# A change to a kernel

A Trainium2 kernel in Tile. Each change is traced through the code before it is run; then its result is given, and at the end why.

## The inputs

From the reference program:

~~~python
D_MODEL = 2048
BATCH = 1
SEQ = 256
DEPTH = 1
HEAD_DIM = 64
N_NSA_HEADS = D_MODEL // (2 * HEAD_DIM)
N_NSA_KV = N_NSA_HEADS // 4
NSA_HPG = N_NSA_HEADS // N_NSA_KV
N_SB_HEADS = D_MODEL // (4 * HEAD_DIM)
N_FOX_HEADS = D_MODEL // (4 * HEAD_DIM)
MIX_WIDTH = (N_NSA_HEADS + N_SB_HEADS + N_FOX_HEADS) * HEAD_DIM
CMP_LEN = 32
CMP_STRIDE = 16
SLC_LEN = 64
SLC_TOPK = 8
WINDOW = 512
Q_BLOCK = 128
N_GROUPS = 4
EXPERTS_PER_GROUP = 4
N_EXPERTS = N_GROUPS * EXPERTS_PER_GROUP
INNER_TOPK = 2
D_FF_EXPERT = D_MODEL // 8
ALPHA = (2 * DEPTH) ** 0.25
BETA_INIT = (8 * DEPTH) ** -0.25
EPS = 1e-5
NEG_BIG = -1e30
SEL_BONUS = 1e6
NSA_Q_W = N_NSA_HEADS * HEAD_DIM
NSA_KV_W = N_NSA_KV * HEAD_DIM
SB_W = N_SB_HEADS * HEAD_DIM
FOX_W = N_FOX_HEADS * HEAD_DIM
PROJ_SIZES = (NSA_Q_W, NSA_KV_W, NSA_KV_W, NSA_KV_W, NSA_KV_W, NSA_KV_W, NSA_KV_W, 3 * N_NSA_HEADS, SB_W, SB_W, SB_W, FOX_W, FOX_W, FOX_W, N_FOX_HEADS)
V_PARTS = (2, 4, 6, 10, 13)
F32 = jnp.float32
~~~

The reference program's inputs, by name, type and shape:

~~~text
x: float32 [1, 256, 2048]
w_in: float32 [1, 2048, 5688]
cmp_pos_k: float32 [1, 32, 64]
cmp_w1_k: float32 [1, 32, 64, 64]
cmp_w2_k: float32 [1, 64, 64]
cmp_pos_v: float32 [1, 32, 64]
cmp_w1_v: float32 [1, 32, 64, 64]
cmp_w2_v: float32 [1, 64, 64]
fox_forget_bias: float32 [1, 8]
norm_nsa: float32 [1, 1024]
norm_sb: float32 [1, 512]
norm_fox: float32 [1, 512]
w_out: float32 [1, 2048, 2048]
ln1_g: float32 [1, 2048]
ln1_b: float32 [1, 2048]
router_group_w: float32 [1, 2048, 4]
router_group_b: float32 [1, 4]
router_expert_w: float32 [1, 2048, 16]
router_expert_b: float32 [1, 16]
expert_w_gate: float32 [1, 16, 2048, 256]
expert_w_up: float32 [1, 16, 2048, 256]
expert_w_down: float32 [1, 16, 256, 2048]
ln2_g: float32 [1, 2048]
ln2_b: float32 [1, 2048]
~~~

## The kernel

This version passes the check below. Parts that the changes do not touch are left out, as marked.

~~~python
from contextlib import ExitStack
import numpy as np
import concourse.bacc as bacc
import concourse.bass as bass
import concourse.tile as tile
from concourse import mybir
from concourse._compat import with_exitstack
from concourse.bass_utils import run_bass_kernel_spmd
from concourse.masks import make_identity
F32 = mybir.dt.float32
F32R = mybir.dt.float32r
I32 = mybir.dt.int32
U32 = mybir.dt.uint32
AF = mybir.ActivationFunctionType
ALU = mybir.AluOpType
AX = mybir.AxisListType
PSUM = bass.MemoryType.PSUM
DRAM = bass.MemoryType.DRAM
P = 128
T = 256
D = 2048
KT = D // P
HD = 64
NCMP = 15
NG = 4
EPG = 4
DFF = 256
ALPHA = 2.0 ** 0.25
EPS = 1e-5
FAR = 1e33
NEG = -1e30
SLOPE = [float(np.float32(2.0 ** (-8.0 * i / 16.0))) for i in range(1, 17)]
# ... lines 33 to 37 left out
):
    nc = tc.nc
    V, A, G, PE = nc.vector, nc.scalar, nc.gpsimd, nc.tensor
    cst = ctx.enter_context(tc.tile_pool(name="cst", bufs=1))
    wp = ctx.enter_context(tc.tile_pool(name="wp", bufs=3))
    dram = ctx.enter_context(tc.tile_pool(name="dram", bufs=1, space=DRAM))
    ring = ["w"]
    slots = {"w": lambda: wp.tile([P, 2048], F32, name="raw", bufs=5)}
    nld = [0]
    def new_slot():
        raw = slots[ring[nld[0] % len(ring)]]()
        nld[0] += 1
        return raw
    class Piece:
        def __init__(self, src, shape, eng=None, parts=1):
            self.src, self.a, self.b, self.eng = src, shape[0], shape[1], eng
            self.v = new_slot()[:, :self.a * self.b].rearrange("p (a b) -> p a b", a=self.a)
            self.halves = []
            if parts == 1:
                nc.sync.dma_start(self.v, src)
        def load(self, i):
            m = slice(i * self.a // 2, (i + 1) * self.a // 2)
            nc.sync.dma_start(self.v[:, m, :], self.src[:, m, :])
        def split(self):
            i, m = len(self.halves), self.a // 2
            n = m * self.b
            hi = wp.tile([P, 1024], F32R, name="hi", bufs=4)
            lo = wp.tile([P, 1024], F32R, name="lo", bufs=4)
            r = lambda t: t[:, :n].rearrange("p (a b) -> p a b", a=m)
            v = self.v[:, i * m:i * m + m, :]
            A.activation(r(hi), v, AF.Copy)
            (self.eng or V).tensor_tensor(r(lo), v, r(hi).bitcast(F32), op=ALU.subtract)
            self.halves.append((r(hi), r(lo)))
        def __getitem__(self, i):
            m = self.a // 2
            while len(self.halves) <= i // m:
                self.split()
            h, l = self.halves[i // m]
            return h[:, i % m, :], l[:, i % m, :]
    early = []
    def piece(src, shape):
        return early.pop(0) if early else Piece(src, shape)
    A.preload_act_table_set("natural_log_exp_and_others")
    ident = cst.tile([P, P], F32, name="ident")
    make_identity(nc, ident)
    ones = cst.tile([P, P], F32, name="ones")
    V.memset(ones, 1.0)
    epsc = cst.tile([P, 1], F32, name="epsc")
    V.memset(epsc, EPS)
    big = ctx.enter_context(tc.tile_pool(name="big", bufs=1))
    hi_t = big.tile([P, KT * T], F32R, name="hi_t")
    lo_t = big.tile([P, KT * T], F32R, name="lo_t")
    full = big.tile([P, KT * T], F32, name="full")
    by_k = lambda t: t.rearrange("p (k n) -> p k n", k=KT)
    by_t = lambda t: t.rearrange("p (t n) -> p t n", t=2)
    psp = ctx.enter_context(tc.tile_pool(name="psp", bufs=2, space=PSUM))
    def ps_proj():
        return psp.tile([P, 512], F32, name="pj", bufs=2)
    def ps_s():
        return psp.tile([P, 512], F32, name="s", bufs=3)
    def ps_t():
        return psp.tile([P, 512], F32, name="t", bufs=2)
    def ps_o():
        return psp.tile([P, 512], F32, name="o", bufs=1)
    pe_order = ctx.enter_context(ExitStack())
    pe_order.enter_context(tc.manual_schedule(engines={mybir.EngineType.PE}))
    steps = []
    now = [0]
    def later(delay, *fns, front=False):
        new = [(now[0] + delay + i, fn) for i, fn in enumerate(fns)]
        at = 0 if front else len(steps)
        steps[at:at] = new
    def tick():
        now[0] += 1
        if steps and steps[0][0] <= now[0]:
            steps.pop(0)[1]()
    def flush():
        while steps:
            steps.pop(0)[1]()
    yT, yTh, yTl = by_k(full), by_k(hi_t), by_k(lo_t)
    def mix(mm, t, kq, w, k4s=range(4)):
        for k4 in k4s:
            k = kq * 4 + k4
            h, l = w[k4]
            ts = slice(t * P, t * P + P)
            PE.matmul(mm[t], yTh[:, k, ts], h, start=k == 0, stop=False)
            PE.matmul(mm[t], yTl[:, k, ts], h, start=False, stop=False)
            PE.matmul(mm[t], yTh[:, k, ts], l, start=False, stop=k == KT - 1)
            tick()
    with tc.tile_pool(name="pa", bufs=1) as pa, \
# ... lines 128 to 130 left out
        def mm_T(o, w, k):
            h, l = w[k]
            PE.matmul(o, h, xh[:, k, :], start=k == 0, stop=False)
            PE.matmul(o, h, xl[:, k, :], start=False, stop=False)
            PE.matmul(o, l, xh[:, k, :], start=False, stop=k == KT - 1)
        def proj_T(src=None, n=P, bank=None):
            if src is None:
                src = wt[nt[0]]
                nt[0] += 1
            w = piece(src, (KT, n))
            o = (bank or ps_proj)()[0:n, 0:T]
            for k in range(KT):
                mm_T(o, w, k)
                if k % 2:
                    tick()
            return o
# ... lines 147 to 163 left out
        def whole(gen):
            for _ in gen:
                pass
# ... lines 167 to 176 left out
        for q in range(4):
            w2[q % 2].split()
            ks_, src = slice(q * 4, q * 4 + 4), xs[q // 2][:, (q % 2) * 4:(q % 2) * 4 + 4, :]
            A.activation(xh[:, ks_, :], src, AF.Copy)
            V.tensor_tensor(xl[:, ks_, :], src, xh[:, ks_, :], op=ALU.subtract)
            for j, k0 in (((0, q * 4),) if q % 2 == 0 else ((1, q * 4 - 4), (0, q * 4), (1, q * 4))):
                for k in range(k0, k0 + 4):
                    mm_T(first_two[j], w2[j], k)
        pq = ctxa.enter_context(ExitStack())
        pq_ = pq.enter_context(tc.tile_pool(name="pq", bufs=1))
# ... lines 187 to 189 left out
        blkm = pa.tile([P, 8], F32, name="blkm")
        V.memset(blkm, 1.0)
        G.affine_select(out=blkm, in_=blkm, pattern=[[-16, 8]], base=0, channel_multiplier=1,
                        compare_op=ALU.is_ge, fill=0.0)
        G.affine_select(out=blkm, in_=blkm, pattern=[[16, 8]], base=15, channel_multiplier=-1,
                        compare_op=ALU.is_ge, fill=0.0)
        w2k = pa.tile([HD, 2, HD], F32, name="w2k")
        w2v = pa.tile([HD, HD], F32, name="w2v")
        KC = pa.tile([P, 2, 2, 16], F32, name="KC")
        V.memset(KC, 0.0)
        VZ = pa.tile([P, 2, 8, HD], F32, name="VZ")
        def cmp_inputs(kv):
            w1t = pq_.tile([P, 16, HD], F32, name="w1t", bufs=2)
            nc.sync.dma_start(w1t, w1[kv])
            ks = pq_.tile([P, 5, T], F32, name="ks", bufs=2)
            G.memset(ks[:, 4, :], 0.0)
            G.memset(ks[HD:P, 0:4, T - 1:T], 0.0)
            post = pq_.tile([P, 16], F32, name="post", bufs=2)
            nc.sync.dma_start(post, pos[kv])
            G.tensor_copy(ks[:, 4, 0:32:2], post)
            return w1t, ks
        def cmp_store(ks, c, o):
            ga, gb = 2 * c, 2 * c + 1
            A.activation(ks[0:64, ga, :], o[0:64, :], AF.Copy)
            V.tensor_copy(ks[64:128, ga, 0:T - 1], o[0:64, 1:T])
            A.activation(ks[0:64, gb, :], o[64:128, :], AF.Copy)
            V.tensor_copy(ks[64:128, gb, 0:T - 1], o[64:128, 1:T])
        def cmp_hidden(w1t, ks):
# ... lines 218 to 220 left out
            hb = pq_.tile([HD, 1], F32, name="hb")
            V.tensor_copy(hb, hp[0:HD, 60:61])
            hx = pq_.tile([HD, 64], F32, name="hx")
# ... lines 224 to 226 left out
            u = pq_.tile([HD, 64], F32, name="u")
# ... lines 228 to 235 left out
            hg = pq_.tile([HD, 4, 16], F32, name="hg")
            V.tensor_tensor(hg.rearrange("p g n -> p (g n)"), u, hx, op=ALU.mult)
            return hg
        def cmp_keys(hg):
            kp = ps_s()
            PE.matmul(kp[:, 0:64], w2k.rearrange("p a b -> p (a b)"), hg.rearrange("p g n -> p (g n)"),
                      start=True, stop=True)
            kpv = kp[:, 0:64].rearrange("p (gp hf n) -> p gp hf n", gp=2, hf=2)
            V.tensor_copy(KC[0:64, :, 0, 0:NCMP], kpv[0:64, :, 0, 0:NCMP])
            V.tensor_copy(KC[64:128, :, 1, 0:NCMP], kpv[64:128, :, 1, 0:NCMP])
        def cmp_values(hg):
            hr = pq_.tile([HD, 4, 8, 16], F32, name="hr")
# ... lines 248 to 275 left out
        sm = pq_.tile([P, T], F32, name="sm")
        V.tensor_copy(sm[0:72, :], so)
        gt = pa.tile([P, 2, 48], F32, name="gt")
        gtf = gt.rearrange("p a b -> p (a b)")
        gtv = gt.rearrange("p t (g h j) -> p g t h j", g=4, h=4)
        def gates_turn():
            gps = ps_t()
            for t in range(2):
                PE.transpose(gps[:, t * 48:t * 48 + 48], sm[0:48, t * P:t * P + P], ident[0:48, 0:48])
            V.tensor_scalar(gtf, gps[:, 0:96], -1.0, 80.0, op0=ALU.mult, op1=ALU.min)
            A.activation(gtf, gtf, AF.Exp)
            V.tensor_scalar(gtf, gtf, 1.0, None, op0=ALU.add)
            V.reciprocal(gtf, gtf)
        fb = pa.tile([P, 1], F32, name="fb")
        nc.sync.dma_start(fb[64:72, :], foxb)
        ff = slice(64, 72)
        lf = pq_.tile([P, T], F32, name="lf")
        lx = pq_.tile([P, T], F32, name="lx")
        V.tensor_scalar(lx[ff], sm[ff], fb[ff], None, op0=ALU.add)
        A.activation(lf[ff], lx[ff], AF.Abs)
        A.activation(lf[ff], lf[ff], AF.Exp, scale=-1.0)
        A.activation(lf[ff], lf[ff], AF.Ln, bias=1.0)
        V.scalar_tensor_tensor(lf[ff], lx[ff], 0.0, lf[ff], op0=ALU.min, op1=ALU.subtract)
        onesr = pq_.tile([P, T], F32, name="onesr")
        V.memset(onesr[ff], 1.0)
        cT = pq_.tile([P, T], F32, name="cT")
        V.tensor_tensor_scan(cT[ff], onesr[ff], lf[ff], 0.0, ALU.mult, ALU.add)
        cq = pa.tile([P, 2, 8], F32, name="cq")
        cd = dram.tile([8, T], F32, name="cd")
        nc.scalar.dma_start(cd, cT[ff])
        def decay_turn():
            cps = ps_t()
            for t in range(2):
                PE.transpose(cps[:, t * 8:t * 8 + 8], cT[ff, t * P:t * P + P], ident[ff, 64:72])
            V.tensor_copy(cq.rearrange("p a b -> p (a b)"), cps[:, 0:16])
        dist = pa.tile([P, 384], F32, name="dist")
        idist = pq_.tile([P, 384], I32, name="idist")
# ... lines 313 to 315 left out
        G.affine_select(out=dist[:, 0:128], in_=dist[:, 0:128], pattern=[[-1, 128]], base=0,
                        channel_multiplier=1, compare_op=ALU.is_ge, fill=FAR)
        G.affine_select(out=dist[:, 128:384], in_=dist[:, 128:384], pattern=[[-1, 256]], base=128,
                        channel_multiplier=1, compare_op=ALU.is_ge, fill=FAR)
        idc = pq_.tile([P, 2, 16], I32, name="idc")
        G.iota(idc, pattern=[[128, 2], [-16, 16]], base=-31, channel_multiplier=1)
        dc = pa.tile([P, 2, 16], F32, name="dc")
        G.tensor_copy(dc, idc)
        G.affine_select(out=dc, in_=dc, pattern=[[128, 2], [-16, 16]], base=-31,
                        channel_multiplier=1, compare_op=ALU.is_ge, fill=FAR)
        G.memset(dc[:, :, 15:16], FAR)
        bc = pa.tile([P, 2, 16, 16], F32, name="bc")
# ... lines 328 to 333 left out
        rowok = pa.tile([P, 2], F32, name="rowok")
        V.memset(rowok, 1.0)
        G.affine_select(out=rowok, in_=rowok, pattern=[[128, 2]], base=-31, channel_multiplier=1,
                        compare_op=ALU.is_ge, fill=0.0)
        halves = ((slice(0, 64), slice(64, 128)), (slice(64, 128), slice(0, 64)))
        def split_q(o, q):
            for half, (own, oth) in enumerate(halves):
                A.activation(q[own, half, :], o[own, :], AF.Copy, scale=0.125)
            for half, (own, oth) in enumerate(halves):
                V.scalar_tensor_tensor(q[oth, half, :], o[own, :], 0.125, q[own, half, :].bitcast(F32),
                                       op0=ALU.mult, op1=ALU.subtract)
        def split_k(o, kh, kl):
            for half, (own, oth) in enumerate(halves):
                A.activation(kh[own, half, :], o[own, :], AF.Copy)
                A.activation(kh[oth, half, :], o[own, :], AF.Copy)
            for half, (own, oth) in enumerate(halves):
                for to in (own, oth):
                    V.tensor_tensor(kl[to, half, :], o[own, :], kh[own, half, :].bitcast(F32), op=ALU.subtract)
        def scores(out, q, kh, kl):
            PE.matmul(out, q, kh, start=True, stop=False)
            PE.matmul(out, q, kl, start=False, stop=True)
        def keys():
            kk = pa.tile([P, 1024], F32R, name="kk", bufs=4)
            return kk
        q2s = {}
        qT = yT[:, 8:16, :]
        pcT = pa.tile([P, 2, T], F32, name="pcT")
        def proj_q(c):
            o = proj_T()
            A.activation(qT[:, c, :], o, AF.Copy, scale=0.125)
            q2s[c] = pa.tile([P, 2, T], F32R, name="q2", bufs=5)
            split_q(o, q2s[c])
        def compressed(gp):
# ... lines 367 to 371 left out
            pc = pa.tile([P, 2, 8, 16], F32, name="pc")
            m16 = pa.tile([P, 2, 8], F32, name="m16")
            s16 = pa.tile([P, 2, 8], F32, name="s16")
            V.tensor_tensor(pc, scv, bc[:, :, gp * 8:gp * 8 + 8, :], op=ALU.add)
            V.tensor_reduce(m16, pc, axis=AX.X, op=ALU.max)
            V.tensor_tensor(pc, pc, m16[:, :, :, None].to_broadcast([P, 2, 8, 16]), op=ALU.subtract)
            A.activation(pc, pc, AF.Exp)
            V.tensor_reduce(s16, pc, axis=AX.X, op=ALU.add)
# ... lines 380 to 385 left out
            def turn():
                pcp = ps_t()
                for t in range(2):
                    PE.transpose(pcp[:, t * P:t * P + P], pc[:, t].rearrange("p s n -> p (s n)"), ident)
                V.tensor_copy(pcT[:, gp, :], pcp[:, 0:T])
# ... lines 391 to 398 left out
        lnc = pq_.tile([P, 2, KT], F32, name="lnc")
        nc.sync.dma_start(lnc, ln1c)
        rwt = pq_.tile([P, KT, 32], F32, name="rwt")
        nc.sync.dma_start(rwt, rw)
        rbt = pq_.tile([P, 20], F32, name="rbt")
        nc.sync.dma_start(rbt, rb.to_broadcast([P, 20]))
        gw = cst.tile([P, KT, 32], F32, name="gw")
        bw = pq_.tile([P, KT, 32], F32, name="bw")
        V.tensor_tensor(gw, rwt, lnc[:, 0, :][:, :, None].to_broadcast([P, KT, 32]), op=ALU.mult)
        V.tensor_tensor(bw, rwt, lnc[:, 1, :][:, :, None].to_broadcast([P, KT, 32]), op=ALU.mult)
        crow = pq_.tile([P, 2, 32], F32, name="crow")
        V.tensor_reduce(crow[:, 0, :], gw.rearrange("p k e -> p e k"), axis=AX.X, op=ALU.add)
        V.tensor_reduce(crow[:, 1, :], bw.rearrange("p k e -> p e k"), axis=AX.X, op=ALU.add)
        cc = cst.tile([P, 2, 20], F32, name="cc")
        def router_sums():
            cps = ps_t()
            PE.matmul(cps[:, 0:64], ones, crow.rearrange("p a b -> p (a b)"), start=True, stop=True)
            V.tensor_copy(cc[:, 0, :], cps[:, 0:20])
            V.tensor_tensor(cc[:, 1, :], cps[:, 32:52], rbt, op=ALU.add)
        later(1, router_sums)
        rank = cst.tile([P, 16], F32, name="rank")
        ranki = pq_.tile([P, 16], I32, name="ranki")
        G.iota(ranki, pattern=[[-1, 16]], base=16, channel_multiplier=0)
        G.tensor_copy(rank, ranki)
        ut = cst.tile([P, P], F32, name="ut")
        G.affine_select(out=ut, in_=ones, pattern=[[1, P]], base=0, channel_multiplier=-1,
                        compare_op=ALU.is_gt, fill=0.0)
        sif = cst.tile([P, P], F32, name="sif")
        sii = pq_.tile([P, P], I32, name="sii")
        G.iota(sii, pattern=[[1, P]], base=1, channel_multiplier=0)
        G.tensor_copy(sif, sii)
        info = cst.tile([P, 2, 20], F32, name="info")
        tidi = pq_.tile([P, 2], I32, name="tidi")
        G.iota(tidi, pattern=[[128, 2]], base=1, channel_multiplier=1)
        G.tensor_copy(info[:, :, 16], tidi)
        G.memset(info[:, :, 17:20], 0.0)
        KW = [[keys().rearrange("p (a b n) -> p a b n", a=2, b=2) for _ in range(2)] for gp in range(2)]
# ... lines 436 to 438 left out
        flush()
        pq.close()
        pw = ctxa.enter_context(tc.tile_pool(name="pw", bufs=2))
        SVW = pw.tile([P, 2, 512], F32, name="VV")
        whole(proj_N(0, SVW))
        gain = pa.tile([P, KT], F32, name="gain")
        nc.sync.dma_start(gain, gains)
        def store_y(c, o, ssq, first):
            A.activation(yT[:, c, :], o, AF.Copy)
            if first:
                A.activation(ssq, o, AF.Square)
            else:
                sq = pw.tile([P, T], F32, name="sq")
                A.activation(sq, o, AF.Square)
                G.tensor_tensor(ssq, ssq, sq, op=ALU.add)
        def finish_group(c0, c1, ssq, split=False):
            ps = ps_t()
            PE.matmul(ps[:, :T], ones, ssq, start=True, stop=True)
            rs = pw.tile([P, T], F32, name="rs", bufs=1)
            A.activation(rs, ps[:, :T], AF.Ln, bias=epsc, scale=1.0 / ((c1 - c0) * P))
            A.activation(rs, rs, AF.Exp, scale=-0.5)
            for c in range(c0, c1):
                V.scalar_tensor_tensor(yT[:, c, :], yT[:, c, :], gain[:, c:c + 1], rs, op0=ALU.mult, op1=ALU.mult)
                if split:
                    split_y(c, c + 1)
        def split_y(c0, c1):
            for c in range(c0, c1):
                A.activation(yTh[:, c, :], yT[:, c, :], AF.Copy)
                V.tensor_tensor(yTl[:, c, :], yT[:, c, :], yTh[:, c, :], op=ALU.subtract)
        def transposes(blocks, k):
            tp = ps_t()
            for j, b in enumerate(blocks):
                PE.transpose(tp[:, j * P:j * P + P], b, ident)
            pt = pw.tile([P, 384], F32, name="pt", bufs=4)
            if k % 2 == 0:
                A.activation(pt, tp[:, 0:384], AF.Copy)
            else:
                V.tensor_copy(pt, tp[:, 0:384])
            return pt
        ssq_n = pw.tile([P, T], F32, name="ssq")
        SBV = pw.tile([P, 2, 512], F32, name="VV")
        sbv = proj_N(1, SBV)
        def nsa(c):
# ... lines 482 to 489 left out
            mx = pw.tile([P, 2, 2, 2], F32, name="mx")
            sm8 = pw.tile([P, 2, 2, 2], F32, name="sm8")
            prs = []
            for half in range(2):
                head = (gp * 2 + half) * 4 + h
                bias = pw.tile([P, 384], F32, name="bias")
                G.tensor_scalar(bias, dist, -SLOPE[head], None, op0=ALU.mult)
                pr = pw.tile([P, 2, 384], F32, name="bg", bufs=5)
# ... lines 498 to 516 left out
            def turn(half, br):
                pts[half, br] = transposes([prs[half][:, br, j * P:j * P + P] for j in range(3)], br)
# ... lines 519 to 549 left out
        def pair_inputs():
            kk = keys().rearrange("p (a b n) -> p a b n", a=2, b=2)
            kh, kl = kk[:, 0], kk[:, 1]
            split_k(proj_T(bank=ps_s), kh, kl)
            q = pa.tile([P, 2, T], F32R, name="q2", bufs=5)
            split_q(proj_T(), q)
            return q, kh, kl
        def pair_scores(q, kh, kl):
            s0, s1 = ps_s(), ps_s()
            for t, s in enumerate((s0, s1)):
                for half in range(2):
                    scores(s[:, half * T:half * T + T], q[:, half, t * P:t * P + P], kh[:, half, :], kl[:, half, :])
            return s0.rearrange("p (a b) -> p a b", a=2)[:, :, 0:P], s1
        def pair_values(blocks, vt, p, c, ssq, delay, finish):
            pts, ob = [], []
            def turn(half):
                pts.append(transposes(blocks[half], half))
            def values(half):
                if not ob:
                    ob.append(ps_o()[:, :T])
                oh, pt = ob[0][half * 64:half * 64 + 64, :], pts[half]
                vc = slice((2 * p + half) * HD, (2 * p + half + 1) * HD)
                PE.matmul(oh, vt[:, 0, vc], pt[:, 0:T], start=True, stop=False)
                PE.matmul(oh[:, P:T], vt[:, 1, vc], pt[:, T:T + P], start=False, stop=True)
                if half == 1:
                    store_y(c, ob[0], ssq, p == 0)
                    if p == 3:
                        later(5, finish, front=True)
            later(delay, lambda: turn(0), lambda: turn(1), lambda: values(0), lambda: values(1))
        seg = pa.tile([P, 768], F32, name="seg")
# ... lines 580 to 582 left out
        ssq_s = pw.tile([P, T], F32, name="ssq")
        d0 = lambda t: t[:, 0:256].rearrange("p (a b) -> p a b", a=2)
        def stick(p, *qk):
            s0, s1 = pair_scores(*qk)
            e = pw.tile([P, 768], F32, name="bg", bufs=5)
# ... lines 588 to 591 left out
            sp = pw.tile([P, 768], F32, name="bg", bufs=5)
# ... lines 593 to 595 left out
            for dd in (d0, d1):
                G.affine_select(out=dd(sp), in_=dd(sp), pattern=[[0, 2], [-1, P]], base=0, channel_multiplier=1,
                                compare_op=ALU.is_gt, fill=0.0)
            V.tensor_tensor_scan(sp[:, ::-1], seg[:, ::-1], sp[:, ::-1], 0.0, ALU.mult, ALU.add)
            V.tensor_tensor(d0(e), s0, d0(sp), op=ALU.subtract)
            V.tensor_tensor(e[:, 256:768], s1, sp[:, 256:768], op=ALU.subtract)
            for dd in (d0, d1):
                G.affine_select(out=dd(e), in_=dd(e), pattern=[[0, 2], [-1, P]], base=0, channel_multiplier=1,
                                compare_op=ALU.is_gt, fill=NEG)
            A.activation(e, e, AF.Exp)
            blocks = [[e[:, half * P:half * P + P], e[:, 256 + half * T:256 + half * T + P],
# ... lines 607 to 611 left out
        FV = pw.tile([P, 2, 512], F32, name="VV")
        whole(proj_N(2, FV))
        ssq_f = pw.tile([P, T], F32, name="ssq")
        def forget_bias(p):
            cb = pw.tile([P, 2, T], F32, name="cb")
            nc.scalar.dma_start(cb, cd[2 * p:2 * p + 2, :][None, :, :].to_broadcast([P, 2, T]))
            fbias = pw.tile([P, 2, 384], F32, name="bg", bufs=5)
            for half in range(2):
                hd = 2 * p + half
                for t in range(2):
                    w = P * (t + 1)
                    G.tensor_scalar(fbias[:, half, t * P:t * P + w], cb[:, half, 0:w], -1.0, cq[:, t, hd:hd + 1],
                                    op0=ALU.mult, op1=ALU.add)
            for sl in (slice(0, P), slice(T, T + P)):
                G.affine_select(out=fbias[:, :, sl], in_=fbias[:, :, sl], pattern=[[0, 2], [-1, P]], base=0,
                                channel_multiplier=1, compare_op=ALU.is_ge, fill=NEG)
            return fbias
        def finish_last():
            finish_group(12, 16, ssq_f, split=True)
        def forget(p, fbias, *qk):
            s0, s1 = pair_scores(*qk)
            mx = pw.tile([P, 2, 2], F32, name="fmx")
            sm4 = pw.tile([P, 2, 2], F32, name="fsm")
            pr = pw.tile([P, 2, 384], F32, name="bg", bufs=5)
            for half in range(2):
                for t in range(2):
                    ks_ = slice(0, 128) if t == 0 else slice(128, 384)
                    sin = s0[:, half, :] if t == 0 else s1[:, half * T:half * T + T]
                    V.tensor_tensor_reduce(pr[:, half, ks_], sin, fbias[:, half, ks_], -1.0, 3e38, ALU.add, ALU.min,
                                           mx[:, half, t:t + 1])
                    A.activation(pr[:, half, ks_], pr[:, half, ks_], AF.Exp, bias=mx[:, half, t:t + 1],
                                 scale=-1.0, accum_out=sm4[:, half, t:t + 1])
            V.reciprocal(sm4, sm4)
            for t in range(2):
                ks_ = slice(0, 128) if t == 0 else slice(128, 384)
                w = 128 if t == 0 else 256
                V.tensor_tensor(pr[:, :, ks_], pr[:, :, ks_], sm4[:, :, t:t + 1].to_broadcast([P, 2, w]), op=ALU.mult)
            blocks = [[pr[:, half, j * P:j * P + P] for j in range(3)] for half in range(2)]
            pair_values(blocks, FV, p, 12 + p, ssq_f, 8, finish_last)
        for p in range(4):
            fbias = forget_bias(p)
            qk = pair_inputs()
            if p < 3:
                later(6 if p < 2 else 8, lambda p=p, b=fbias, qk=qk: forget(p, b, *qk), front=True)
        flush()
        split_y(0, 4)
        forget(3, fbias, *qk)
        split_y(4, 12)
        mm0 = [ps_proj(), ps_proj()]
        for kq in range(4):
            w = piece(wo[0, kq], (4, 512))
            if kq == 3:
                flush()
            for t in range(2):
                mix(mm0, t, kq, w)
    rt = ctx.enter_context(tc.tile_pool(name="rt", bufs=1))
    sidx = rt.tile([P, 5], U32, name="sidx")
    gsl = rt.tile([P, 5, 20], F32, name="gsl")
    flagi = rt.tile([P, 1], I32, name="flagi")
    govi = rt.tile([P, 1], I32, name="govi")
    xgp = ctx.enter_context(tc.tile_pool(name="xgp", bufs=1))
    xgh = xgp.tile([P, KT, T], F32R, name="xgh")
    xgl = xgp.tile([P, KT, T], F32R, name="xgl")
    lng = xgp.tile([P, D], F32, name="lng")
    lnb = xgp.tile([P, D], F32, name="lnb")
    S = xgp.tile([P, 2, 5, P], F32R, name="S")
    rawb = ctx.enter_context(tc.tile_pool(name="rawb", bufs=3))
    slots["r"] = lambda: rawb.tile([P, 2048], F32, name="raw")
    slots["F"] = lambda: by_t(full)[:, 0, :]
    slots["f"] = lambda: by_t(full)[:, 1, :]
    ring[:] = "wrrrwwww"
    nld[0] = 0
    def norm_rows(src):
        for i, t_ in enumerate((lng, lnb)):
            nc.scalar.dma_start(t_[0:1, :], src[i:i + 1, :])
            G.partition_broadcast(t_, t_[0:1, :], channels=P)
    x1h, x1l = by_t(hi_t), by_t(lo_t)
    def gather(g0, g1, k0, k1, pin=True, act_lo=()):
        w = (g1 - g0) * P
        for k in range(k0, k1, 2):
            for src, dst, e in ((x1h, xgh, 0), (x1l, xgl, 1)):
                ps = (ps_proj if e == 0 else ps_t)()
                for j in range(2):
                    for t in range(2):
                        m = PE.matmul(ps[:, j * w:j * w + w], src[:, t, (k + j) * P:(k + j + 1) * P],
                                      S[:, t, g0:g1, :], start=t == 0, stop=t == 1)
                        if pin:
                            tc.keep_in_program_order(m)
                d = dst[:, k:k + 2, 0:w]
                pv = ps[:, 0:2 * w].rearrange("p (a b) -> p a b", a=2)
                if e == 0 or k in act_lo:
                    A.activation(d, pv, AF.Copy)
                else:
                    V.tensor_copy(d, pv)
    def down_psum():
        return [ps_s(), ps_s(), ps_s(), ps_o()]
    def residual(dps, gi, c):
        cs = slice(c * 512, c * 512 + 512)
        for t in range(2):
            PE.matmul(dps[c], S[:, t, gi, :], x1h[:, t, cs], start=t == 0, stop=False)
            PE.matmul(dps[c], S[:, t, gi, :], x1l[:, t, cs], start=False, stop=False)
    with tc.tile_pool(name="pb", bufs=1) as pb, \
            tc.tile_pool(name="pb2", bufs=2) as pb2:
        norm_rows(ln1r)
        vt = by_t(full)
        xv = x.rearrange("(t p) d -> p t d", p=P)
        bst = pb.tile([P, 2, 4, 6], F32, name="bst")
        lgp = [ps_s(), ps_o()]
        mv = pb.tile([P, 2, 2], F32, name="mv")
        rstd = pb.tile([P, 2], F32, name="rstd")
        nmr = pb.tile([P, 2], F32, name="nmr")
        L = pb.tile([P, 2, 20], F32, name="L")
        def row_sums(mm, t, c):
            cs = slice(c * 512, c * 512 + 512)
            V.scalar_tensor_tensor(vt[:, t, cs], vt[:, t, cs], ALPHA, mm[t], op0=ALU.mult, op1=ALU.add)
            V.bn_stats(bst[:, t, c, :], vt[:, t, cs])
        def row_turn(t, c):
            tp = ps_t()
            for j in range(4):
                PE.transpose(tp[:, j * P:j * P + P], vt[:, t, c * 512 + j * P:c * 512 + j * P + P], ident)
            return tp
        def row_copy(tp):
            vT = pb2.tile([P, 4, P], F32, name="vT")
            A.activation(vT.rearrange("p a b -> p (a b)"), tp, AF.Copy)
            return vT
        def row_logits(vT, t, c):
            for j in range(4):
                PE.matmul(lgp[t][:, 0:20], vT[:, j, :], gw[:, c * 4 + j, 0:20],
                          start=c + j == 0, stop=c + j == 6)
        def row_stats(t):
            V.bn_aggr(mv[:, t, :], bst[:, t, :, :])
            A.activation(rstd[:, t:t + 1], mv[:, t, 1:2], AF.Ln, bias=epsc)
            A.activation(rstd[:, t:t + 1], rstd[:, t:t + 1], AF.Exp, scale=-0.5)
        def row_shift(t):
            V.scalar_tensor_tensor(nmr[:, t:t + 1], mv[:, t, 0:1], -1.0, rstd[:, t:t + 1], op0=ALU.mult, op1=ALU.mult)
        def logits(t):
            V.scalar_tensor_tensor(L[:, t, :], cc[:, 0, :], nmr[:, t:t + 1], cc[:, 1, :], op0=ALU.mult, op1=ALU.add)
            V.scalar_tensor_tensor(L[:, t, :], lgp[t][:, 0:20], rstd[:, t:t + 1], L[:, t, :], op0=ALU.mult, op1=ALU.add)
        def n_norm(t, c):
            vv = vt[:, t, c * 512:c * 512 + 512]
            A.activation(vv, vv, AF.Identity, bias=nmr[:, t:t + 1], scale=rstd[:, t:t + 1])
        def n_gain(t, c):
            cs = slice(c * 512, c * 512 + 512)
            V.tensor_tensor(vt[:, t, cs], vt[:, t, cs], lng[:, cs], op=ALU.mult)
        def n_bias(t, c, eng=G):
            cs = slice(c * 512, c * 512 + 512)
            eng.tensor_tensor(vt[:, t, cs], vt[:, t, cs], lnb[:, cs], op=ALU.add)
        def n_hi(t, c):
            cs = slice(c * 512, c * 512 + 512)
            A.activation(x1h[:, t, cs], vt[:, t, cs], AF.Copy)
        def n_lo(t, c):
            cs = slice(c * 512, c * 512 + 512)
            V.tensor_tensor(x1l[:, t, cs], vt[:, t, cs], x1h[:, t, cs], op=ALU.subtract)
        def load_x(c):
            cs = slice(c * 512, c * 512 + 512)
            nc.sync.dma_start(vt[:, :, cs], xv[:, :, cs])
        def rows_done(mm, c):
            tps = {}
            def logit(t):
                row_logits(row_copy(tps[t]), t, c)
            for t in range(2):
                row_sums(mm, t, c)
            later(5, lambda: tps.update({0: row_turn(0, c)}), lambda: tps.update({1: row_turn(1, c)}),
                  lambda: logit(0), lambda: logit(1))
        for c in range(1, 3):
            load_x(c - 1)
            rows_done(mm0 if c == 1 else mm, c - 1)
            mm = [ps_proj() if c % 2 == 0 else ps_s() for _ in range(2)]
            for kq in range(4):
                w = piece(wo[c, kq], (4, 512))
                for t in range(2):
                    mix(mm, t, kq, w)
        for c in (2, 3):
            load_x(c)
        rows_done(mm, 2)
        order = tc.manual_schedule(engines={mybir.EngineType.DVE, mybir.EngineType.Activation,
                                            mybir.EngineType.Pool})
        order.__enter__()
        mm = [ps_s(), ps_s()]
        hl = [piece(wo[3, 0], (4, 512)), piece(wo[3, 1], (4, 512))]
        mix(mm, 0, 0, hl[0])
        hl.append(piece(wo[3, 2], (4, 512)))
        mix(mm, 0, 1, hl[1])
        mix(mm, 1, 0, hl[0])
        hl.append(piece(wo[3, 3], (4, 512)))
        mix(mm, 0, 2, hl[2])
        mix(mm, 1, 1, hl[1])
        ring[:] = "wwwwwrrrwwfF" + "wwwrrrwwf" * 12
        nld[0] = 0
        first = [Piece(egu[0, 0], (4, 512), eng=G)]
        mix(mm, 0, 3, hl[3])
        row_sums(mm, 0, 3)
        row_stats(0)
        row_shift(0)
        mix(mm, 1, 2, hl[2])
        first[0].split()
        tp0 = row_turn(0, 3)
        n_norm(0, 0)
        n_norm(0, 1)
        vT0 = row_copy(tp0)
        n_norm(0, 2)
        n_norm(0, 3)
        mix(mm, 1, 3, hl[3], range(2))
        row_logits(vT0, 0, 3)
        mix(mm, 1, 3, hl[3], range(2, 4))
        for c in range(4):
            n_gain(0, c)
            n_bias(0, c)
        n_hi(0, 0)
        row_sums(mm, 1, 3)
        tp1 = row_turn(1, 3)
        vT1 = row_copy(tp1)
        row_stats(1)
        n_lo(0, 0)
        row_shift(1)
        row_logits(vT1, 1, 3)
        n_norm(1, 0)
        n_norm(1, 1)
        logits(0)
        logits(1)
        lgr, lex = L[:, :, 0:4], L[:, :, 4:20]
        def b3(ap, n):
            return ap[:, :, None].to_broadcast([P, 2, n])
        def first_max(src, n, name):
            m = pb.tile([P, 2], F32, name=name + "m")
            V.tensor_reduce(m, src, axis=AX.X, op=ALU.max)
            eq = pb.tile([P, 2, n], F32, name=name + "e")
            V.tensor_tensor(eq, src, b3(m, n), op=ALU.is_equal)
            V.tensor_tensor(eq, eq, rank[:, None, 0:n].to_broadcast([P, 2, n]), op=ALU.mult)
            r = pb.tile([P, 2], F32, name=name + "r")
            V.tensor_reduce(r, eq, axis=AX.X, op=ALU.max)
            V.tensor_tensor(eq, eq, b3(r, n), op=ALU.is_equal)
            return m, eq
        gm, og = first_max(lgr, 4, "g")
        ogf = og.rearrange("p a b -> p (a b)")
        pp = ps_s()
        PE.matmul(pp[:, 0:8], ut, ogf, start=True, stop=False)
        PE.matmul(pp[:, 4:8], ones, og[:, 0, :], start=False, stop=True)
        cn = pb.tile([P, 4], F32, name="cn")
        pm = pb.tile([P, 2, 4], F32, name="pm")
        pm1 = pm.rearrange("p a b -> p (a b)")
        def one_hots(g2):
            for t in range(2):
                V.tensor_tensor(S[:, t, g2:g2 + 2], pm[:, t, g2:g2 + 2][:, :, None].to_broadcast([P, 2, P]),
                                sif[:, None, :].to_broadcast([P, 2, P]), op=ALU.is_equal)
        n_gain(1, 0)
        n_bias(1, 0)
        V.scalar_tensor_tensor(pm1, pp[:, 0:8], 1.0, ogf, op0=ALU.add, op1=ALU.mult)
        one_hots(0)
        PE.matmul(pp[:, 8:12], ones, og[:, 0, :], start=True, stop=False)
        PE.matmul(pp[:, 8:12], ones, og[:, 1, :], start=False, stop=True)
        n_gain(1, 1)
        n_bias(1, 1)
        V.tensor_scalar(cn, pp[:, 8:12], 128.0, None, op0=ALU.is_gt)
        n_hi(0, 1)
        n_norm(1, 2)
        n_hi(0, 2)
        n_norm(1, 3)
        n_hi(0, 3)
        n_gain(1, 2)
        n_bias(1, 2)
        n_lo(0, 1)
        n_gain(1, 3)
        n_bias(1, 3)
        n_hi(1, 0)
        n_lo(1, 0)
        n_hi(1, 1)
        n_lo(0, 2)
        n_lo(1, 1)
        gather(0, 2, 0, 4, pin=False, act_lo=(2,))
        n_hi(1, 2)
        n_lo(0, 3)
        n_lo(1, 2)
        gather(0, 2, 4, 8, pin=False, act_lo=(6,))
        n_hi(1, 3)
        n_lo(1, 3)
        dps = down_psum()
        residual(dps, 0, 0)
        gather(0, 2, 8, 12, pin=False)
        residual(dps, 0, 1)
        residual(dps, 0, 2)
        gather(0, 2, 12, 16, pin=False, act_lo=(14,))
        residual(dps, 0, 3)
        one_hots(2)
        first.append(Piece(egu[0, 1], (4, 512)))
        first[0].split()
        first[1].split()
        first[1].split()
        early += first
        order.__exit__(None, None, None)
        pe_order.close()
        eg = pb.tile([P, 2, 4], F32, name="eg")
        V.tensor_tensor(eg, lgr, b3(gm, 4), op=ALU.subtract)
        A.activation(eg, eg, AF.Exp)
        gwt = pb.tile([P, 2], F32, name="gwt")
        V.tensor_reduce(gwt, eg, axis=AX.X, op=ALU.add)
        V.reciprocal(gwt, gwt)
        pen = pb.tile([P, 2, 4], F32, name="pen")
        V.tensor_scalar(pen, og, 1.0, 1e30, op0=ALU.subtract, op1=ALU.mult)
        le = pb.tile([P, 2, 16], F32, name="le")
        v4 = lambda t_: t_.rearrange("p t (g e) -> p t g e", g=4)
        V.tensor_tensor(v4(le), v4(lex), pen[:, :, :, None].to_broadcast([P, 2, 4, 4]), op=ALU.add)
        m1, o1 = first_max(le, 16, "a")
        V.scalar_tensor_tensor(le, o1, -3e30, le, op0=ALU.mult, op1=ALU.add)
        m2, o2 = first_max(le, 16, "b")
        dd = pb.tile([P, 2], F32, name="dd")
        V.tensor_tensor(dd, m2, m1, op=ALU.subtract)
        A.activation(dd, dd, AF.Exp)
        wa = pb.tile([P, 2], F32, name="wa")
        V.tensor_scalar(wa, dd, 1.0, None, op0=ALU.add)
        V.reciprocal(wa, wa)
        V.scalar_tensor_tensor(wa, wa, 1.0 / ALPHA, gwt, op0=ALU.mult, op1=ALU.mult)
        V.tensor_tensor(dd, dd, wa, op=ALU.mult)
        V.tensor_tensor(o1, o1, b3(wa, 16), op=ALU.mult)
        V.tensor_tensor(o2, o2, b3(dd, 16), op=ALU.mult)
        V.tensor_tensor(info[:, :, 0:16], o1, o2, op=ALU.add)
        po = pb.tile([P, 2], F32, name="po")
        V.tensor_reduce(po, pm, axis=AX.X, op=ALU.max)
        V.tensor_scalar(po, po, -128.0, None, op0=ALU.add)
        for t in range(2):
            V.tensor_scalar(S[:, t, 4, :], sif, po[:, t:t + 1], None, op0=ALU.is_equal)
        fl = pb.tile([P, 2], F32, name="fl")
        V.tensor_reduce(fl[:, 0:1], cn, axis=AX.X, op=ALU.max)
        V.tensor_tensor(cn, cn, rank[:, 12:16], op=ALU.mult)
        V.tensor_reduce(fl[:, 1:2], cn, axis=AX.X, op=ALU.max)
        V.tensor_copy(flagi, fl[:, 0:1])
        V.tensor_scalar(fl[:, 1:2], fl[:, 1:2], -1.0, 4.0, op0=ALU.mult, op1=ALU.add)
        V.tensor_scalar(fl[:, 1:2], fl[:, 1:2], 3.0, None, op0=ALU.min)
        V.tensor_copy(govi, fl[:, 1:2])
    with tc.tile_pool(name="pm", bufs=1) as pm_, \
            tc.tile_pool(name="pm2", bufs=2) as pm2:
        norm_rows(ln2r)
        nhalf = pm_.tile([P, 1], F32, name="nhalf")
        V.memset(nhalf, -0.5)
        def gate_up(xh_, xl_, sl, srcs, gate):
            gu = ps_proj()
            for kq in range(4):
                w = piece(srcs[kq], (4, 512))
                for k4 in range(4):
                    k = kq * 4 + k4
                    h, l = w[k4]
                    PE.matmul(gu, xh_[:, k, sl], h, start=k == 0, stop=False)
                    PE.matmul(gu, xl_[:, k, sl], h, start=False, stop=False)
                    PE.matmul(gu, xh_[:, k, sl], l, start=False, stop=k == KT - 1)
            hs = pm_.tile([P, DFF], F32, name="hs")
            A.activation(hs, gu[:, 0:DFF], AF.Silu)
            V.scalar_tensor_tensor(hs, hs, gate, gu[:, DFF:512], op0=ALU.mult, op1=ALU.mult)
            tp = ps_t()
            for j in range(2):
                PE.transpose(tp[:, j * P:j * P + P], hs[:, j * P:j * P + P], ident)
            hh = pm2.tile([P, 2, P], F32R, name="hh")
            hl = pm2.tile([P, 2, P], F32R, name="hl")
            tv = tp[:, 0:256].rearrange("p (a b) -> p a b", a=2)
            A.activation(hh, tv, AF.Copy)
            V.tensor_tensor(hl, tv, hh.bitcast(F32), op=ALU.subtract)
            return hh, hl
        def down(hh, hl, srcs, dps, last):
            for half in range(2):
                w = piece(srcs[half], (2, 1024))
                for k in range(2):
                    h, l = w[k]
                    for c2 in range(2):
                        o = dps[half * 2 + c2]
                        cs = slice(c2 * 512, c2 * 512 + 512)
                        PE.matmul(o, hh[:, k, :], h[:, cs], start=False, stop=False)
                        PE.matmul(o, hl[:, k, :], h[:, cs], start=False, stop=False)
                        PE.matmul(o, hh[:, k, :], l[:, cs], start=False, stop=last and k == 1)
        def second_norm(dps, gi):
            xr = by_t(full)[:, 0, :]
            st = pm2.tile([P, 4, 6], F32, name="st")
            for c in range(4):
                V.bn_stats(st[:, c, :], dps[c])
            mv2 = pm2.tile([P, 2], F32, name="mv2")
            V.bn_aggr(mv2, st)
            V.tensor_scalar(mv2[:, 1:2], mv2[:, 1:2], EPS / (ALPHA * ALPHA), None, op0=ALU.add)
            rs2 = pm2.tile([P, 2], F32, name="rs2")
            G.tensor_tensor(rs2[:, 0:1], mv2[:, 1:2], nhalf, op=ALU.pow)
            V.scalar_tensor_tensor(rs2[:, 1:2], mv2[:, 0:1], -1.0, rs2[:, 0:1], op0=ALU.mult, op1=ALU.mult)
            for c in range(4):
                cs = slice(c * 512, c * 512 + 512)
                A.activation(xr[:, cs], dps[c], AF.Identity, bias=rs2[:, 1:2], scale=rs2[:, 0:1])
                last = gi == NG - 1
                (V if last else G).tensor_tensor(xr[:, cs], xr[:, cs], lng[:, cs], op=ALU.mult)
                (V if last and c > 1 else G).tensor_tensor(xr[:, cs], xr[:, cs], lnb[:, cs], op=ALU.add)
            G.indirect_dma_start(out=out, out_offset=bass.IndirectOffsetOnAxis(ap=sidx[:, gi:gi + 1], axis=0),
                                 in_=xr, in_offset=None, bounds_check=T - 1, oob_is_err=False)
        def run_expert(i):
            g, e = divmod(i, EPG)
            return gate_up(xgh, xgl, slice(g % 2 * P, g % 2 * P + P), [egu[i, kq] for kq in range(4)],
                           gsl[:, g, i:i + 1])
        def gates(gs):
            gp_ = ps_t()
            for g in gs:
                for t in range(2):
                    PE.matmul(gp_[:, g * 20:g * 20 + 20], S[:, t, g, :].bitcast(F32), info[:, t, :],
                              start=t == 0, stop=t == 1)
            V.tensor_copy(gsl[:, gs[0]:gs[-1] + 1, :].rearrange("p a b -> p (a b)"),
                          gp_[:, gs[0] * 20:gs[-1] * 20 + 20])
        gates([0])
        nxt = run_expert(0)
        gates([1, 2, 3, 4])
        ti = pm_.tile([P, 5], F32, name="ti")
        V.tensor_scalar(ti, gsl[:, :, 16], -1.0, 0.0, op0=ALU.add, op1=ALU.max)
        tz = pm_.tile([P, 5], F32, name="tz")
        V.tensor_scalar(tz, gsl[:, :, 16], 0.0, 4096.0, op0=ALU.is_equal, op1=ALU.mult)
        V.tensor_tensor(tz, tz, ti, op=ALU.add)
        V.tensor_copy(sidx, tz)
        for i in range(16):
            g, e = divmod(i, EPG)
            cur = nxt
            if i == 7:
                gather(2, 4, 0, KT)
            if i < 15:
                nxt = run_expert(i + 1)
            if e == 0 and g > 0:
                dps = down_psum()
                for c in range(4):
                    residual(dps, g, c)
            down(*cur, [edn[i, hf] for hf in range(2)], dps, e == EPG - 1)
            if e == EPG - 1:
                second_norm(dps, g)
        flag = nc.values_load(flagi[0:1, 0:1], min_val=0, max_val=1)
        with tc.If(flag > 0):
            gov = nc.values_load(govi[0:1, 0:1], engines=[mybir.EngineType.SP], min_val=0, max_val=NG - 1)
            gather(4, 5, 0, KT)
            go = pm2.tile([P, EPG], F32, name="go")
            V.tensor_reduce(go, gsl[:, 4, 0:16].rearrange("p (g e) -> p e g", g=NG), axis=AX.X, op=ALU.add)
            dps = down_psum()
            for c in range(4):
                residual(dps, 4, c)
            egv = egu.rearrange("(g e) q p a b -> g e q p (a b)", g=NG)
            edv = edn.rearrange("(g e) q p a b -> g e q p (a b)", g=NG)
            for e in range(EPG):
                cur = gate_up(xgh, xgl, slice(0, P),
                              [egv[bass.ds(gov, 1), e, kq].rearrange("o p (a b) -> p (o a) b", a=4) for kq in range(4)],
                              go[:, e:e + 1])
                down(*cur, [edv[bass.ds(gov, 1), e, hf].rearrange("o p (a b) -> p (o a) b", a=2) for hf in range(2)],
                     dps, e == EPG - 1)
            second_norm(dps, 4)
def kernel(x, w_in, cmp_pos_k, cmp_w1_k, cmp_w2_k, cmp_pos_v, cmp_w1_v, cmp_w2_v, fox_forget_bias,
           norm_nsa, norm_sb, norm_fox, w_out, ln1_g, ln1_b, router_group_w, router_group_b,
           router_expert_w, router_expert_b, expert_w_gate, expert_w_up, expert_w_down, ln2_g, ln2_b):
    c = np.ascontiguousarray
    a = lambda t: np.asarray(t)
    x, w, w_out = a(x)[0], a(w_in)[0], a(w_out)[0]
    def heads_first(t):
        return t.reshape((2, 2, 4, HD) + t.shape[1:]).swapaxes(1, 2).reshape(t.shape)
    def swap_cols(t):
        return heads_first(t.T).T
    nq = swap_cols(w[:, 0:1024])
    ck, cv, sk, sv, wk, wv = (w[:, 1024 + 256 * i:1280 + 256 * i] for i in range(6))
    ng = w[:, 2560:2608]
    sbq, sbk, sbv, fq, fk, fv = (w[:, 2608 + 512 * i:3120 + 512 * i] for i in range(6))
    ffw = w[:, 5680:5688]
    def tpieces(m):
        n = m.shape[1] // P
        return [m[:, i * P:(i + 1) * P].reshape(KT, P, P).transpose(1, 0, 2) for i in range(n)]
    nqp = tpieces(nq)
    chunks = tpieces(ck) + tpieces(cv) + nqp[:4] + tpieces(sk) + tpieces(wk) + nqp[4:]
    for q_, k_ in ((sbq, sbk), (fq, fk)):
        for kc, qc in zip(tpieces(k_), tpieces(q_)):
            chunks += [kc, qc]
    wt = c(np.stack(chunks))
    wn = c(np.stack([m.reshape(4, 4, P, 512).transpose(0, 2, 1, 3)
                     for m in (np.concatenate([sv, wv], 1), sbv, fv)]))
    wsm = np.concatenate([ng, np.zeros((D, 16), w.dtype), ffw], 1).reshape(KT, P, 72).transpose(1, 0, 2)
    pos = np.stack([a(t)[0].reshape(16, 2, HD).transpose(1, 2, 0).reshape(P, 16) for t in (cmp_pos_k, cmp_pos_v)])
    w1 = np.stack([a(t)[0].reshape(16, P, HD).transpose(1, 0, 2) for t in (cmp_w1_k, cmp_w1_v)])
    w2 = np.stack([a(cmp_w2_k)[0], a(cmp_w2_v)[0]])
    foxb = a(fox_forget_bias)[0].reshape(8, 1)
    gains = np.concatenate([heads_first(a(norm_nsa)[0]), a(norm_sb)[0], a(norm_fox)[0]]).reshape(KT, P).T
    wor = np.concatenate([heads_first(w_out[0:1024]), w_out[1024:]], 0)
    wo = wor.reshape(4, 4, P, 4, 512).transpose(3, 0, 2, 1, 4)
    ln1c = np.stack([a(t)[0].reshape(KT, P).T for t in (ln1_g, ln1_b)], 1)
    ln1r = np.stack([a(ln1_g)[0], a(ln1_b)[0]])
    ln2r = np.stack([a(ln2_g)[0], a(ln2_b)[0]])
    rw = np.concatenate([a(router_group_w)[0], a(router_expert_w)[0], np.zeros((D, 12), w.dtype)], 1)
    rw = rw.reshape(KT, P, 32).transpose(1, 0, 2)
    rb = np.concatenate([a(router_group_b), a(router_expert_b)], 1)
    egu = np.concatenate([a(expert_w_gate)[0], a(expert_w_up)[0]], 2).reshape(16, 4, 4, P, 512).transpose(0, 1, 3, 2, 4)
# ... lines 1092 to 1098 left out
    aps = [nc.dram_tensor(k, v.shape, mybir.dt.from_np(v.dtype), kind="ExternalInput").ap() for k, v in feeds.items()]
    o = nc.dram_tensor("out_0_dram", (T, D), F32, kind="ExternalOutput").ap()
# ... lines 1101 to 1105 left out
~~~

## The check

Each version is built for the chip and then run in the instruction-level simulator with its race detector on. The run must end, and the outputs must be finite and agree with the reference within bounds. A version can fail by a data race, a semaphore race, a deadlock, NaN or inf, wrong values, a read of memory that it has not written, or a refusal by the build. The simulator fills memory that was never written with NaN and refuses most reads of bytes that still belong to an earlier tile. Tile gives a tile its slot at its first write; tiles of one tag take their slots in the order in which the code first writes them, while other ready work may be reordered; a deadlock over slots is found when the kernel is built.

## Change 1, to the kernel above

~~~diff
--- before.py
+++ after.py
@@ -759,9 +759,9 @@
         def n_hi(t, c):
             cs = slice(c * 512, c * 512 + 512)
             A.activation(x1h[:, t, cs], vt[:, t, cs], AF.Copy)
-        def n_lo(t, c):
+        def n_lo(t, c, eng=V):
             cs = slice(c * 512, c * 512 + 512)
-            V.tensor_tensor(x1l[:, t, cs], vt[:, t, cs], x1h[:, t, cs], op=ALU.subtract)
+            eng.tensor_tensor(x1l[:, t, cs], vt[:, t, cs], x1h[:, t, cs], op=ALU.subtract)
         def load_x(c):
             cs = slice(c * 512, c * 512 + 512)
             nc.sync.dma_start(vt[:, :, cs], xv[:, :, cs])
@@ -817,17 +817,20 @@
         for c in range(4):
             n_gain(0, c)
             n_bias(0, c)
+        logits(0)
         n_hi(0, 0)
+        n_hi(0, 1)
         row_sums(mm, 1, 3)
         tp1 = row_turn(1, 3)
         vT1 = row_copy(tp1)
         row_stats(1)
         n_lo(0, 0)
+        n_lo(0, 1, G)
+        n_hi(0, 2)
         row_shift(1)
         row_logits(vT1, 1, 3)
         n_norm(1, 0)
         n_norm(1, 1)
-        logits(0)
         logits(1)
         lgr, lex = L[:, :, 0:4], L[:, :, 4:20]
         def b3(ap, n):
@@ -854,6 +857,9 @@
             for t in range(2):
                 V.tensor_tensor(S[:, t, g2:g2 + 2], pm[:, t, g2:g2 + 2][:, :, None].to_broadcast([P, 2, P]),
                                 sif[:, None, :].to_broadcast([P, 2, P]), op=ALU.is_equal)
+        n_hi(0, 3)
+        n_norm(1, 2)
+        n_norm(1, 3)
         n_gain(1, 0)
         n_bias(1, 0)
         V.scalar_tensor_tensor(pm1, pp[:, 0:8], 1.0, ogf, op0=ALU.add, op1=ALU.mult)
@@ -862,44 +868,36 @@
         PE.matmul(pp[:, 8:12], ones, og[:, 1, :], start=False, stop=True)
         n_gain(1, 1)
         n_bias(1, 1)
-        V.tensor_scalar(cn, pp[:, 8:12], 128.0, None, op0=ALU.is_gt)
-        n_hi(0, 1)
-        n_norm(1, 2)
-        n_hi(0, 2)
-        n_norm(1, 3)
-        n_hi(0, 3)
         n_gain(1, 2)
         n_bias(1, 2)
-        n_lo(0, 1)
+        n_hi(1, 0)
+        n_lo(1, 0)
         n_gain(1, 3)
         n_bias(1, 3)
-        n_hi(1, 0)
-        n_lo(1, 0)
+        n_lo(0, 2)
         n_hi(1, 1)
-        n_lo(0, 2)
+        gather(0, 2, 0, 4, pin=False, act_lo=(2,))
         n_lo(1, 1)
-        gather(0, 2, 0, 4, pin=False, act_lo=(2,))
         n_hi(1, 2)
         n_lo(0, 3)
+        gather(0, 2, 4, 8, pin=False, act_lo=(4, 6))
         n_lo(1, 2)
-        gather(0, 2, 4, 8, pin=False, act_lo=(6,))
         n_hi(1, 3)
-        n_lo(1, 3)
         dps = down_psum()
         residual(dps, 0, 0)
-        gather(0, 2, 8, 12, pin=False)
+        gather(0, 2, 8, 12, pin=False, act_lo=(10,))
+        n_lo(1, 3)
+        first[0].split()
         residual(dps, 0, 1)
         residual(dps, 0, 2)
         gather(0, 2, 12, 16, pin=False, act_lo=(14,))
         residual(dps, 0, 3)
+        V.tensor_scalar(cn, pp[:, 8:12], 128.0, None, op0=ALU.is_gt)
         one_hots(2)
         first.append(Piece(egu[0, 1], (4, 512)))
-        first[0].split()
         first[1].split()
         first[1].split()
         early += first
-        order.__exit__(None, None, None)
-        pe_order.close()
         eg = pb.tile([P, 2, 4], F32, name="eg")
         V.tensor_tensor(eg, lgr, b3(gm, 4), op=ALU.subtract)
         A.activation(eg, eg, AF.Exp)
@@ -938,6 +936,8 @@
         V.tensor_scalar(fl[:, 1:2], fl[:, 1:2], -1.0, 4.0, op0=ALU.mult, op1=ALU.add)
         V.tensor_scalar(fl[:, 1:2], fl[:, 1:2], 3.0, None, op0=ALU.min)
         V.tensor_copy(govi, fl[:, 1:2])
+        order.__exit__(None, None, None)
+        pe_order.close()
     with tc.tile_pool(name="pm", bufs=1) as pm_, \
             tc.tile_pool(name="pm2", bufs=2) as pm2:
         norm_rows(ln2r)
~~~

### Trace

1. The diff, in order.
 - `n_lo` gains `eng=V`; it writes `x1l` (`lo_t`) from `vt` and `x1h`.
 - `logits(0)` moves up; it reads `lgp[0]` (PSUM tag s), `nmr`, `rstd` and `cc`. `n_hi(0,1)`, `n_lo(0,1,G)` and `n_hi(0,2)` also move up.
 - `n_hi(0,3)`, `n_norm(1,2)` and `n_norm(1,3)` go before `n_gain(1,0)`.
 - The read of `pp[:, 8:12]` into `cn` leaves its place after `n_bias(1,1)` and lands after `residual(dps, 0, 3)`.
 - The n_hi/n_lo calls are interleaved differently with the gathers, and the `act_lo` tuples change.
 - The second `first[0].split()` moves earlier.
 - The closing of `order` and `pe_order` moves to the end of the routing block.

2. Is `n_lo(0, 1, G)` legal on Pool? `vt`, `x1h` and `x1l` are all in SBUF, so the instruction has no PSUM operand, from which Pool is barred. Its inputs come from `n_bias(0,1)` on Pool and `n_hi(0,1)` on Activation, both already written in the code above it. Tile tracks the dependencies, and Pool order holds `n_bias(0,3)` before it. Legal.

3. Does `logits(0)` read complete data? `row_logits(vT0, 0, 3)` precedes it in program order, as do `row_stats(0)` and `row_shift(0)`. `L[:, 0, :]` is first written by its own first instruction. Complete.

4. Does an early n_hi overwrite `yTh` while mix reads it? `x1h` with t=0, chunk 1 covers flat columns 512..1023 of `hi_t`, which is k=2 and 3 of `yTh`. The last mix, `mix(mm, 1, 3, hl[3], range(2, 4))`, stands before every n_hi, so the WAR edge points backwards in the program. Activation then waits on PE work already issued, with no loop.

5. Does each gather have its chunk?
 - k 0..3 is columns 0..511, chunk 0: n_lo(0,0) and n_lo(1,0) precede.
 - k 4..7 is chunk 1: n_lo(0,1) on Pool and n_lo(1,1) precede.
 - k 8..11 is chunk 2: n_lo(0,2) and n_lo(1,2) precede.
 - k 12..15 is chunk 3: n_lo(0,3) and n_lo(1,3) precede.
 All sources are written first.

6. Hi/lo ring, `bufs=4`: two splits of `first[0]` and two of `first[1]` make four live pairs. The earlier pairs from `hl[3]` are last read by the mix already issued. No shortage.

7. How long does `pp` live now? `pp = ps_s()`, with `name="s", bufs=3`. It is first written by `PE.matmul(pp[:, 0:8], ut, ...)`. Its readers are the `pm1` instruction and `V.tensor_scalar(cn, pp[:, 8:12], 128.0, ...)`. The slot is released only after the second of these, which now follows `residual(dps, 0, 3)`.

8. What does `down_psum()` ask for? It returns `[ps_s(), ps_s(), ps_s(), ps_o()]`. Slots of tag s, counted by first write:
 - `residual(dps,0,0)` first writes dps[0]. The two mm tiles were last read by `row_sums(mm, 0, 3)` and `row_sums(mm, 1, 3)`, and lgp[0] by `logits(0)`; all three are released. Live: pp, dps[0].
 - `residual(dps,0,1)` writes dps[1]. Live: pp, dps[0], dps[1], so 3 of 3.
 - `residual(dps,0,2)` needs a fourth slot. dps[0] and dps[1] stay live until `second_norm`. Only the release of pp can serve it.

9. Can DVE reach the cn read before that? `order` covers DVE, and PE is also under `manual_schedule`; both are still open here. The DVE order near the spot is: the low copies of gather 8..12, `n_lo(1,3)`, the subtract of `first[0].split()` on Pool instead (`eng=G`), then the low copies of gather 12..16, then cn. In `gather(0, 2, 12, 16, act_lo=(14,))`, k=12 with e=1 takes `V.tensor_copy(d, pv)`, since 12 is not in the tuple. That copy reads a `ps_t` tile filled by the gather matmuls for k=12.

10. Where do those matmuls stand on PE? After `residual(dps, 0, 1)` and `residual(dps, 0, 2)` in program order. `pin=False` only omits `keep_in_program_order`, while the manual PE schedule is still in force. So dps[2]'s first matmul waits for pp's release. The release waits for cn on DVE, cn stands behind the k=12 low copy, and the copy waits for gather matmuls that stand behind dps[2]'s first matmul. The cycle closes.

11. Did the removed position break this cycle? Formerly cn came after `n_bias(1,1)`, ahead of every gather copy, so pp was free before dps[2]. Even without the k=12 copy, cn depends on nothing after residual 2; it is the copy in between that closes the loop.

12. Weighing: operands, sources and rings in steps 2 to 6 hold. The slot cycle of steps 7 to 10 depends on no timing, only on three tag-s slots and two fixed orders. It is met while the schedule is built, before any value is computed. The forecast is a deadlock. The remaining doubt is whether the manual schedule is as strict on DVE as its use suggests.

Verdict before the run: it deadlocks (chance of passing: 4 in 100).

### Result

The version deadlocked.

~~~text
DeadlockException: Deadlock detected!
Tile raw_5433 (needed by I-5434, InstDMACopy from kernel.py::57) is waiting for a slot of tag 'raw' (without tag= or offset=, a tile's tag is its name) of pool 'rawb' (bufs=3); all of that tag's slots are held by raw_5194, raw_5216, raw_5238.
Tile s_4921 (needed by I-4960, InstMatmult from kernel.py::711) is waiting for a slot of tag 's' (without tag= or offset=, a tile's tag is its name) of pool 'psp' (bufs=3); all of that tag's slots are held by s_4841, s_4919, s_4920.
Tile raw_5292 (needed by I-5293, InstDMACopy from kernel.py::57) is waiting for a slot of tag 'raw' (without tag= or offset=, a tile's tag is its name) of pool 'wp' (bufs=5); all of that tag's slots are held by raw_4995, raw_5101, raw_5123, raw_5172, raw_5270.
If the tiles on a line above must be live at the same time, raise bufs= for their tag or give some of them another tag.
  line 1101, in kernel: with tile.TileContext(nc) as tc:
~~~

## Trying a fix

Steps 7 to 10 found it: `s_4921` is dps[2], wanted by matmul I-4960 at line 711; its three slots are held by `s_4841` (pp), `s_4919` and `s_4920` (dps[0], dps[1]). The `raw` and `rawb` waits follow from the stall. The read into `cn` must precede `residual(dps, 0, 2)`.

~~~diff
--- before.py
+++ after.py
@@ -890,8 +890,8 @@
         first[0].split()
         residual(dps, 0, 1)
+        V.tensor_scalar(cn, pp[:, 8:12], 128.0, None, op0=ALU.is_gt)
         residual(dps, 0, 2)
         gather(0, 2, 12, 16, pin=False, act_lo=(14,))
         residual(dps, 0, 3)
-        V.tensor_scalar(cn, pp[:, 8:12], 128.0, None, op0=ALU.is_gt)
         one_hots(2)
         first.append(Piece(egu[0, 1], (4, 512)))
~~~

On DVE the `cn` read now follows only work whose matmuls stand before dps[2] on PE, so pp is released and tag s never needs more than three slots. No tile or byte is added, and `cn` is still read only later. The remaining risk is a second fault hidden by the stall, in the longer manual schedule or the raw rings; recounting the rings in program order shows none. Chance of passing: 90 in 100.

The patched version passed the check.

The run confirms that moving the `cn` read, with the rest of the change kept, cures the fault for the check; the patched version was not run on a chip. "must precede `residual(dps, 0, 2)`" is too strict: by step 11 it must stand ahead of the k=12 low copy on DVE. The patch gives up the deferral of `cn` past the last gather and `residual(dps, 0, 3)`.

## Why change 1 failed

When all slots of its tag are held, a PSUM slot goes to the next tile at that tile's first write, and only after the last use of an earlier tile, here its last reader, has run. With both engines in a fixed order, that reader must not stand behind work that needs the waiting write or anything ordered behind that write. That the slot is given at the first write comes from the check's description, that `pp` still held one from the message, and the orders from `manual_schedule` in the code. Before the change, `cn` was computed ahead of every gather copy, so `pp` was free in time.

On a chip. The build stops while the instructions are being ordered, so no program exists and nothing reaches a chip.

The trace in hindsight. The forecast was right, by the real cause: steps 7 to 10 decided it. Step 9 has one slip: "the low copies of gather 8..12" on DVE. With `act_lo=(10,)` only the k=8 low copy is on DVE; k=10 goes to Activation. Likewise "the low copies of gather 12..16" is one copy, k=12, as the same step then says. Neither alters the loop. The doubt in step 12, how strict the manual order is on DVE, is settled as far as this case goes: the build found the deadlock, and the patched version, which moves only `cn`, passed. No deciding step rested on left-out lines.

To carry over. When a change moves the last reader of a PSUM tile later under a manual schedule, count the slots of its tag at each first write in between, and check whether that reader stands behind work that waits for one of those writes or for an instruction ordered behind it.
